# A change to a kernel

A Trainium2 kernel in Tile. Each change is traced through the code before it is run; then its result is given, and at the end why.

## The inputs

From the reference program:

~~~python
D_MODEL = 1024
BATCH = 1
SEQ = 2048
DEPTH = 1
DEC_BATCH = 1
DEC_SEQ = 32
PAST_LEN = 512
CHUNK = 64
D_MIX = D_MODEL
D_POOL = D_MIX // 2
D_HG = D_MIX - D_POOL
POOL_WINDOWS = (2, 4, 8, 16)
N_POOL_GROUPS = len(POOL_WINDOWS)
POOL_GROUP = D_POOL // N_POOL_GROUPS
POOL_HIST = max(POOL_WINDOWS) - 1
HG_HEAD_DIM = 128
HG_HEADS = D_HG // HG_HEAD_DIM
D_IN = D_POOL + 4 * D_HG
D_FF = -(-8 * D_MODEL // (3 * 256)) * 256
EPS = 1e-6
kernel_name = "hymba_pool_hgrn2_stream_step"
_drawn_inputs = setup_inputs
def setup_inputs(seed: int = 0) -> dict:
    key = jax.random.key(seed)
    ks = jax.random.split(key, 20)
    f32 = jnp.float32
    def nrm(k, shape, scale):
        return jax.random.normal(k, shape, f32) * scale
    return {
        "x_prompt": nrm(ks[0], (BATCH, SEQ, D_MODEL), 1.0),
        "x_sample": nrm(ks[1], (DEC_BATCH, DEC_SEQ, D_MODEL), 1.0),
        "cache_pool": nrm(ks[2], (DEPTH, DEC_BATCH, POOL_HIST, D_POOL), 1.0),
        "state_hgrn": nrm(ks[3], (DEPTH, DEC_BATCH, HG_HEADS, HG_HEAD_DIM, HG_HEAD_DIM), 0.5),
        "g_pre_mix": 1.0 + nrm(ks[4], (DEPTH, D_MODEL), 0.05),
        "w_in": nrm(ks[5], (DEPTH, D_MODEL, D_IN), D_MODEL ** -0.5),
        "w_pool": nrm(ks[6], (DEPTH, N_POOL_GROUPS, POOL_GROUP, POOL_GROUP), POOL_GROUP ** -0.5),
        "pool_scale": 1.0 + nrm(ks[7], (DEPTH, D_POOL), 0.05),
        "lb_logits": nrm(ks[8], (DEPTH + 1, D_HG), 0.5),
        "g_hg_norm": 1.0 + nrm(ks[9], (DEPTH, HG_HEAD_DIM), 0.05),
        "w_out": nrm(ks[10], (DEPTH, D_MIX, D_MODEL), D_MIX ** -0.5),
        "g_post_mix": 1.0 + nrm(ks[11], (DEPTH, D_MODEL), 0.05),
        "g_pre_ffn": 1.0 + nrm(ks[12], (DEPTH, D_MODEL), 0.05),
        "w_gate": nrm(ks[13], (DEPTH, D_MODEL, D_FF), D_MODEL ** -0.5),
        "w_up": nrm(ks[14], (DEPTH, D_MODEL, D_FF), D_MODEL ** -0.5),
        "w_down": nrm(ks[15], (DEPTH, D_FF, D_MODEL), D_FF ** -0.5),
        "g_post_ffn": 1.0 + nrm(ks[16], (DEPTH, D_MODEL), 0.05),
    }
def setup_inputs(seed=0):
    import zlib
    import numpy as np
    out = dict(_drawn_inputs(seed))
    spreads = {}
    factors = {}
    for name, (base, spread) in spreads.items():
        noise = np.random.default_rng([zlib.crc32(name.encode()), seed]).standard_normal(out[name].shape)
        drawn = base * np.exp(spread * noise) if base else spread * noise
        out[name] = __import__('jax').numpy.asarray(drawn.astype(out[name].dtype))
    for name, factor in factors.items():
        out[name] = (out[name] * factor).astype(out[name].dtype)
    return out
~~~

## The kernel

This version passes the check below. Parts that the changes do not touch are left out, as marked.

~~~python
from contextlib import ExitStack
import numpy as np
import concourse.bass as bass
import concourse.tile as tile
from concourse import mybir
F32 = mybir.dt.float32
F32R = mybir.dt.float32r
BF16 = mybir.dt.bfloat16
I32 = mybir.dt.int32
AF = mybir.ActivationFunctionType
ALU = mybir.AluOpType
PSUM = bass.MemoryType.PSUM
P = 128
D = 1024
KD = D // P
NH = 4
DFF = 2816
NJ = DFF // P
SEQ = 2048
HALF = 1024
NS = 32
HIST = 15
WINDOWS = (2, 4, 8, 16)
EPS = 1e-6
NWHL = 5
NSB = 4
LOOK = 1
TMAX = HALF + NS
CHUNK = 128
NCH = HALF // CHUNK
C_ID = 0
C_MASK = P
NGRP = 6
C_RC = C_MASK + NGRP * 64
C_END = C_RC + 4 * 16
def shape_constants():
# ... lines 37 to 44 left out
    for lev in (1, 2, 3, 4):
        h = 1 << lev
        tr = t[(t // h) % 2 == 1]
        m.append((s[:, None] // (2 * h) == tr[None, :] // (2 * h)) & ((s[:, None] // h) % 2 == 0))
    for i, mm in enumerate(m):
        c[:, C_MASK + 64 * i:C_MASK + 64 * (i + 1)] = np.tile(mm.astype(np.float32), (1, 4))
    for g, w in enumerate(WINDOWS):
        c[:, C_RC + 16 * g:C_RC + 16 * (g + 1)] = 1.0 / np.minimum(np.arange(16) + 1, w).astype(np.float32)[None, :]
    return c
def MANUAL(nc):
    return {mybir.EngineType.PE}
def body(tc, ins, outs, cst):
    nc = tc.nc
    ctx = ExitStack()
    with ctx:
        CP = ctx.enter_context(tc.tile_pool(name="cp", bufs=1))
        XP = ctx.enter_context(tc.tile_pool(name="xp", bufs=16))
        ZP = ctx.enter_context(tc.tile_pool(name="zp", bufs=20))
        WP = ctx.enter_context(tc.tile_pool(name="wp", bufs=3))
        SP = ctx.enter_context(tc.tile_pool(name="sp", bufs=2))
        MM = ctx.enter_context(tc.tile_pool(name="mm", bufs=4, space=PSUM))
        AX = ctx.enter_context(tc.tile_pool(name="ax", bufs=4, space=PSUM))
        DP = ctx.enter_context(tc.tile_pool(name="dp", bufs=1, space=bass.MemoryType.DRAM))
        def ztile(name, shape=None, dt=F32):
            return ZP.tile(shape or [P, TMAX], dt, tag="z", name=name)
        def xtile(name):
            return XP.tile([P, TMAX], F32R, tag="x", name=name)
        def mmbank(name="mmb"):
            return MM.tile([P, 512], F32, tag="mm", name=name)
        def axbank(name="axb"):
            return AX.tile([P, 512], F32, tag="ax", name=name)
        def small(name, shape, bufs=4, dt=F32):
            return SP.tile(shape, dt, tag=name, name=name, bufs=bufs)
        def t2(name, shape=None):
            return SP.tile(shape or [P, 512], F32, tag="t2", name=name, bufs=5)
        cons = CP.tile([P, C_END], F32, name="cons")
        nc.sync.dma_start(out=cons, in_=cst)
        ident = cons[:, C_ID:C_ID + P]
        x_p = ins["x_prompt"][0]
        x_s = ins["x_sample"][0]
        w_in = ins["w_in"][0]
        w_out = ins["w_out"][0]
        w_gate = ins["w_gate"][0]
        w_up = ins["w_up"][0]
# ... lines 89 to 91 left out
        vec = CP.tile([P, 32], F32, name="vec")
        for ap, r0, n in ((ins["g_pre_mix"], 0, 8), (ins["g_pre_ffn"], 8, 8), (ins["pool_scale"], 16, 4),
                          (ins["lb_logits"], 20, 8), (ins["g_hg_norm"], 28, 1)):
# ... lines 95 to 99 left out
        lbt = CP.tile([P, 5, 4], F32, name="lbt")
        la, lz = vec[:, 20:24], vec[:, 24:28]
        nc.vector.tensor_tensor(lbt[:, 0], la, lz, ALU.max)
        nc.vector.tensor_tensor(lbt[:, 1], la, lbt[:, 0], ALU.subtract)
        nc.vector.tensor_tensor(lbt[:, 2], lz, lbt[:, 0], ALU.subtract)
        nc.scalar.activation(lbt[:, 1:3], lbt[:, 1:3], AF.Exp)
        nc.vector.tensor_tensor(lbt[:, 2], lbt[:, 1], lbt[:, 2], ALU.add)
        nc.vector.reciprocal(lbt[:, 2], lbt[:, 2])
        nc.vector.tensor_tensor(lbt[:, 3], lbt[:, 1], lbt[:, 2], ALU.mult)
        nc.vector.tensor_scalar(lbt[:, 4], lbt[:, 3], -1.0, 1.0, ALU.mult, ALU.add)
        lb, oml = lbt[:, 3], lbt[:, 4]
        gpm = CP.tile([P, D], F32, name="gpm")
        gpf = CP.tile([P, D], F32, name="gpf")
        nhalf = CP.tile([P, 4], F32, name="nhalf")
        nc.gpsimd.memset(nhalf, -0.5)
        wpool = CP.tile([P, 4, P], F32, name="wpool")
        hist = CP.tile([P, 4, 16], F32, name="hist")
        shist = CP.tile([P, 4, 16], F32, name="shist")
        attn = [CP.tile([P, 4, P], F32, name=f"attn{i}") for i in range(2)]
        cmp_ = [CP.tile([P, 4, 32], F32, name=f"cmp{i}") for i in range(2)]
        cmps = CP.tile([32, 1, 32], F32, name="cmps")
        for tl in attn + cmp_ + [cmps]:
            nc.gpsimd.memset(tl, 0.0)
        nc.vector.memset(hist, 0.0)
        state = [CP.tile([P, P], F32, name=f"state{h}") for h in range(NH)]
        x1d = DP.tile([SEQ + NS, D], F32, name="x1d")
        def late_constants():
            nc.sync.dma_start(out=gpm, in_=ins["g_post_mix"][0:1, :].broadcast_to([P, D]))
            nc.sync.dma_start(out=gpf, in_=ins["g_post_ffn"][0:1, :].broadcast_to([P, D]))
            nc.sync.dma_start(out=wpool, in_=ins["w_pool"][0].rearrange("g c d -> c g d"))
            cachet = ztile("cachet", [HIST, 512])
            nc.sync.dma_start(out=cachet, in_=ins["cache_pool"][0, 0])
            cps = axbank("cps")
            for g in range(4):
                nc.tensor.transpose(cps[:, 16 * g:16 * g + HIST], cachet[:, g * P:(g + 1) * P], ident[0:HIST, 0:HIST])
            nc.vector.tensor_copy(shist[:, :, 0:HIST], cps[:, 0:64].rearrange("p (g t) -> p g t", g=4)[:, :, 0:HIST])
        class Pace:
            t = 0.0
            tasks = []
        def tick(ns):
            Pace.t += ns
        def mm(out, l, r, start, stop, ns):
            nc.tensor.matmul(out, l, r, start=start, stop=stop)
            Pace.t += ns
        def rcost(n):
            return max(107.0, n / 2.4 + 2.5)
        class Task:
            def __init__(self, gen, delay=0.0, after=None):
                self.gen, self.ready, self.after, self.done = gen, Pace.t + delay, after, False
                Pace.tasks.append(self)
            def step(self):
                try:
                    self.ready = Pace.t + next(self.gen)
                except StopIteration:
                    self.done = True
                    Pace.tasks.remove(self)
            def finish(self):
                if self.after is not None and not self.after.done:
                    self.after.finish()
                while not self.done:
                    self.step()
        def poll():
            for tk in list(Pace.tasks):
                if tk.done or (tk.after is not None and not tk.after.done):
                    continue
                if tk.ready <= Pace.t:
                    tk.step()
        def split(raw, zslot=False):
            pool, tag, kw = (ZP, "z", {}) if zslot else (WP, "whl", {"bufs": NWHL})
            hi = pool.tile([P, KD * P], F32R, tag=tag, name="whi", **kw)
            lo = pool.tile([P, KD * P], F32R, tag=tag, name="wlo", **kw)
            nc.scalar.copy(hi, raw)
            nc.gpsimd.tensor_tensor(lo, raw, hi.bitcast(F32), ALU.subtract)
            return raw, hi, lo
        def load_cols(w, c0, zslot=False):
            raw = WP.tile([P, KD * P], F32, tag="wraw", name="wraw")
            nc.sync.dma_start(out=raw.rearrange("p (k c) -> p k c", c=P), in_=w[:, c0:c0 + P].rearrange("(k p) c -> p k c", p=P))
            return split(raw, zslot)
        def load_rows2(w, k, c0):
            raw = WP.tile([P, 2 * 512], F32, tag="wraw", name="wrow")
            nc.sync.dma_start(out=raw.rearrange("p (k c) -> p k c", c=512),
                              in_=w[k * P:(k + 2) * P, c0:c0 + 512].rearrange("(k p) c -> p k c", p=P))
            return split(raw)
        def load_down(j, rawz):
            raw = ztile("wdr", [P, D]) if rawz else WP.tile([P, D], F32, tag="wraw", name="wdr")
            nc.sync.dma_start(out=raw, in_=w_down[j * P:(j + 1) * P, :])
            return split(raw, True)
        class Stream:
            items = []
            got = []
            used = 0
        def want(fn):
            Stream.items.append(fn)
        def ahead(n):
            while len(Stream.got) < min(n, len(Stream.items)):
                Stream.got.append(Stream.items[len(Stream.got)]())
        def take():
            i = Stream.used
            Stream.used += 1
            ahead(i + 1 + LOOK)
            r = Stream.got[i]
            Stream.got[i] = None
            return r
        def gemm_cols(w, act, n0, n1, ps):
            _, hi, lo = w
            n = n1 - n0
            cnt = 3 * len(act)
            i = 0
            for k, (ah, al) in enumerate(act):
                wh, wl = hi[:, k * P:(k + 1) * P], lo[:, k * P:(k + 1) * P]
                for a, b in ((wh, ah), (wh, al), (wl, ah)):
                    mm(ps[:, 0:n], a, b[:, n0:n1], i == 0, i == cnt - 1, rcost(n))
                    i += 1
                poll()
        def rms_stats(src, r):
            st = small("st", [P, 3], bufs=8)
            junk = SP.tile([P, D], BF16, tag="junk", name="junk", bufs=1)
            nc.scalar.activation(junk[0:r], src, AF.Square, accum_out=st[0:r, 0:1])
            nc.gpsimd.tensor_scalar(st[0:r, 1:2], st[0:r, 0:1], 1.0 / D, EPS, ALU.mult, ALU.add)
            nc.gpsimd.tensor_tensor(st[0:r, 2:3], st[0:r, 1:2], nhalf[0:r, 0:1], ALU.pow)
            return st[0:r, 2:3]
        def to_channels(tiles, dst, gcol, col0):
            for k in range(KD):
                ps = axbank("tps")
                for i, xn in enumerate(tiles):
                    nc.tensor.transpose(ps[:, i * P:(i + 1) * P], xn[:, k * P:(k + 1) * P], ident)
                    tick(107)
                n = P * len(tiles)
                hi, lo = dst[k]
                nc.scalar.activation(hi[:, col0:col0 + n], ps[:, 0:n], AF.Copy, scale=gcol[:, k:k + 1])
                nc.vector.scalar_tensor_tensor(lo[:, col0:col0 + n], ps[:, 0:n], gcol[:, k:k + 1],
                                               hi[:, col0:col0 + n].bitcast(F32), ALU.mult, ALU.subtract)
                yield 700.0
        def sample_to_channels(xn, dst, gcol, raw):
            ps = axbank("stps")
            for k in range(KD):
                nc.tensor.transpose(ps[:, k * NS:(k + 1) * NS], xn[0:NS, k * P:(k + 1) * P], ident[0:NS, 0:NS])
                tick(60)
            nc.vector.tensor_tensor(raw, ps[:, 0:KD * NS].rearrange("p (k t) -> p k t", t=NS),
                                    gcol.unsqueeze(2).broadcast_to([P, KD, NS]), ALU.mult)
            for k in range(KD):
                hi, lo = dst[k]
                nc.scalar.copy(hi[:, HALF:TMAX], raw[:, k])
                nc.vector.tensor_tensor(lo[:, HALF:TMAX], raw[:, k], hi[:, HALF:TMAX].bitcast(F32), ALU.subtract)
        def sample_sum(dst, ps, nq):
            nc.vector.tensor_copy(dst, ps[0:32, :])
            for q in range(1, nq):
                nc.vector.tensor_tensor(dst, ps[32 * q:32 * q + 32, :], dst, ALU.add)
        def sample_mm(ps, i, n, l, r):
            q = i % 4
            mm(ps[32 * q:32 * q + 32, :], l, r, i < 4, i >= n - 4, 215.0)
        COL_Q, COL_F, COL_I, COL_G = 512, 1024, 1536, 2048
        KORDER = [4, 5, 6, 7, 2, 3, 0, 1]
        class Half:
            pass
        def make_half(B):
            S = Half()
            S.B = B
            S.T = TMAX if B else HALF
            S.tok0 = HALF if B else 0
            S.blocks = [(0, 352), (352, 704), (704, 1056)] if B else [(0, 512), (512, 1024)]
            S.lead = [(0, 256), (256, 512), (512, 784), (784, 1056)] if B else S.blocks
            if B:
                S.groups = [[0]] + [[j, j + 1] for j in range(1, 19, 2)] + [[19, 20, 21]]
            else:
                S.groups = [[j, j + 1, j + 2] for j in range(0, 18, 3)] + [[18, 19], [20, 21]]
            return S
        def front_norm(S, tg):
            if S.hT is None:
                S.hT = [(xtile(f"hThi{k}"), xtile(f"hTlo{k}")) for k in range(KD)]
                if S.B:
                    S.hsr = SP.tile([P, KD, NS], F32, tag="hs", name="hsr", bufs=1)
                    S.ysr = SP.tile([P, KD, NS], F32, tag="ysr", name="ysr", bufs=1)
            xs = []
            for i in range(4):
                xt = ztile("xt", [P, D])
                r0 = S.tok0 + (tg * 4 + i) * P
                nc.sync.dma_start(out=xt, in_=x_p[r0:r0 + P, :])
                r = rms_stats(xt, P)
                nc.vector.tensor_scalar(xt, xt, r, None, ALU.mult)
                xs.append(xt)
            xq = None
            if S.B and tg == 1:
                xq = ztile("xts", [NS, D])
                nc.sync.dma_start(out=xq, in_=x_s)
                r = rms_stats(xq, NS)
                nc.vector.tensor_scalar(xq, xq, r, None, ALU.mult)
            yield 7000.0
            yield from to_channels(xs, S.hT, g_pre, tg * 512)
            if xq is not None:
                sample_to_channels(xq, S.hT, g_pre, S.hsr)
        def front_loads(S):
            for tg in range(2):
                for k in range(0, KD, 2):
                    want(lambda k=k: load_rows2(w_in, k, COL_I))
            for h in range(NH):
                for c in (COL_F, COL_Q, COL_G):
                    want(lambda c=c, h=h: load_cols(w_in, c + h * P))
            for g in (3, 2, 1, 0):
                want(lambda g=g: load_cols(w_in, g * P))
            for tg in range(2):
                for dh in range(2):
                    for ki in range(0, KD, 2):
                        want(lambda ki=ki, dh=dh: load_rows2(w_out, KORDER[ki], dh * 512))
            for j in S.groups[0] + S.groups[1]:
                pass
        def values(S, tg):
            va, vb = ztile("va", [P, 2, 512]), ztile("vb", [P, 2, 512])
            S.vt += [va[:, 0], va[:, 1], vb[:, 0], vb[:, 1]]
            smp = S.B and tg == 1
            pss = [mmbank("vps") for _ in range(4)]
            sps = axbank("vsps") if smp else None
            for k in range(0, KD, 2):
                raw, hi, lo = take()
                for kk in range(2):
                    ah, al = S.hT[k + kk]
                    cs = slice(kk * 512, kk * 512 + 512)
                    for i in range(4):
                        ts = slice((tg * 4 + i) * P, (tg * 4 + i + 1) * P)
                        for n, (a, b) in enumerate(((ah, hi), (ah, lo), (al, hi))):
                            mm(pss[i], a[:, ts], b[:, cs], k + kk == 0 and n == 0, k + kk == KD - 1 and n == 2, rcost(512))
                        poll()
                    if smp:
                        sample_mm(sps, k + kk, KD, S.hsr[:, k + kk, :], raw[:, cs])
            for i in range(4):
                if i % 2:
                    nc.vector.tensor_copy(S.vt[tg * 4 + i], pss[i])
                else:
                    nc.scalar.copy(S.vt[tg * 4 + i], pss[i])
            if smp:
                S.vs = small("vs", [NS, 512], bufs=1)
                sample_sum(S.vs, sps, 4)
        def head_products(S, h):
            H = Half()
# ... lines 334 to 362 left out
            S.hgrn = task
        def put_y(S, k, cols, raw):
            hi, lo = S.y[k]
            nc.scalar.copy(hi[:, cols], raw)
            nc.vector.tensor_tensor(lo[:, cols], raw, hi[:, cols].bitcast(F32), ALU.subtract)
        def hgrn(S, H, h):
            B, T = S.B, S.T
# ... lines 370 to 375 left out
            if B:
                blks.append((NCH, 0, gb[1][0:32, 384:480]))
            def group(goff, src, pick):
                for c, j, out in blks:
                    c0 = c * P + 32 * j
                    mm(out[:, goff:goff + 16], k_t[:, c0:c0 + 32], pick(src[:, c0:c0 + 32]), True, True, 34.0)
            def half_of(L):
                return lambda ap: ap.rearrange("p (a two l) -> p a two l", two=2, l=L)[:, :, 1, :]
            toff = 0
            def merge(m, tcur):
                nonlocal toff
                L = 1 << m
# ... lines 388 to 398 left out
            def masked(dst, bank, col0, nch, r):
                bv = bank[0:r, col0:col0 + 96 * nch].rearrange("p (c x) -> p c x", x=96)
                for i in range(NGRP):
# ... lines 402 to 406 left out
                    else:
                        L = 1 << (i - 1)
# ... lines 409 to 412 left out
            STEP = 2600.0
# ... lines 414 to 457 left out
            def out_stage(ops, nch, r):
                st = small("ost", [P, 3, 4], bufs=4)
                junk = SP.tile([P, D], BF16, tag="junk", name="junk", bufs=1)
                for c in range(nch):
                    nc.scalar.activation(junk[0:r, 0:P], ops[0:r, c * P:(c + 1) * P], AF.Square, accum_out=st[0:r, 0, c:c + 1])
                nc.gpsimd.tensor_scalar(st[0:r, 1, 0:nch], st[0:r, 0, 0:nch], 1.0 / P, EPS, ALU.mult, ALU.add)
                nc.gpsimd.tensor_tensor(st[0:r, 2, 0:nch], st[0:r, 1, 0:nch], nhalf[0:r, 0:nch], ALU.pow)
                on = t2("on", [P, 4, P])
                nc.vector.tensor_tensor(on[0:r, 0:nch], ops[0:r, 0:nch * P].rearrange("p (c v) -> p c v", v=P),
                                        st[0:r, 2, 0:nch].unsqueeze(2).broadcast_to([r, nch, P]), ALU.mult)
                return on
            def back(on, nch, r):
                yps = axbank("yps")
                for c in range(nch):
                    nc.tensor.transpose(yps[:, c * r:(c + 1) * r], on[0:r, c, :], ident[0:r, 0:r])
                    tick(107)
                return yps
# ... lines 475 to 540 left out
        def vs_of(S):
            return S.vs
        def pool_products(S, g):
            e_t = ztile("e_t")
            es = small("es", [P, 48], bufs=2) if S.B else None
            nc.vector.tensor_copy(e_t[:, 0:HIST], hist[:, g, 0:HIST])
            w = take()
            for n0, n1 in S.blocks:
                ps = mmbank()
                gemm_cols(w, S.hT, n0, n1, ps)
                m = min(n1, HALF) - n0
                nc.scalar.copy(e_t[:, HIST + n0:HIST + n0 + m], ps[:, 0:m])
                if n1 > HALF:
                    nc.vector.tensor_copy(es[:, HIST:HIST + NS], ps[:, m:m + NS])
            S.pool = Task(pool_mix(S, g, e_t, es), 8500.0, after=S.pool)
            pool_window(S, g, e_t, es)
        def pool_window(S, g, e_t, es):
            w = WINDOWS[g]
            def window(src, L, bufs, d, first):
                cur, lev = src, 1
                n = HIST + L
# ... lines 562 to 581 left out
        def pool_mix(S, g, e_t, es):
# ... lines 583 to 592 left out
            if S.B:
# ... lines 594 to 596 left out
                for src, off, out in ((e_t, HALF, outs[2]), (es, NS, outs[4])):
# ... lines 598 to 600 left out
                    npl = SP.tile([HIST, P], F32, tag="kds", name="npl", bufs=2)
                    nc.vector.tensor_copy(npl, ps[0:HIST, 0:P])
                    nc.sync.dma_start(out=out[0, 0, :, g * P:(g + 1) * P], in_=npl)
            return
            yield
        def project(S, tg):
            smp = S.B and tg == 1
            yms = [ztile("ym", [P, D]) for _ in range(4)]
            yss = ztile("yms", [NS, D]) if smp else None
            for dh in range(2):
                ds = slice(dh * 512, dh * 512 + 512)
                pss = [mmbank("ops") for _ in range(4)]
                sps = axbank("osps") if smp else None
                for ki in range(0, KD, 2):
                    k = KORDER[ki]
                    raw, hi, lo = take()
                    for kk in range(2):
                        ah, al = S.y[k + kk]
                        cs = slice(kk * 512, kk * 512 + 512)
                        for i in range(4):
                            ts = slice((tg * 4 + i) * P, (tg * 4 + i + 1) * P)
                            for n, (a, b) in enumerate(((ah, hi), (ah, lo), (al, hi))):
                                mm(pss[i], a[:, ts], b[:, cs], ki + kk == 0 and n == 0, ki + kk == KD - 1 and n == 2, rcost(512))
                            poll()
                        if smp:
                            sample_mm(sps, ki + kk, KD, S.ysr[:, k + kk, :], raw[:, cs])
                for i in range(4):
                    if i % 2:
                        nc.vector.tensor_copy(yms[i][:, ds], pss[i])
                    else:
                        nc.scalar.copy(yms[i][:, ds], pss[i])
                if smp:
                    sample_sum(yss[:, ds], sps, 4)
            S.post.append(Task(post(S, tg, yms, yss), 0.0, after=S.post[-1] if S.post else None))
        def post(S, tg, yms, yss):
            if S.h2T is None:
                S.h2T = [(xtile(f"h2hi{k}"), xtile(f"h2lo{k}")) for k in range(KD)]
                if S.B:
                    S.hs2 = SP.tile([P, KD, NS], F32, tag="hs", name="hs2", bufs=1)
            def one(ym, xsrc, r, row0):
                xh = [t2("xr") for _ in range(2)]
                for i in range(2):
                    nc.sync.dma_start(out=xh[i][0:r], in_=xsrc[:, i * 512:(i + 1) * 512])
                rs = rms_stats(ym, r)
                nc.vector.scalar_tensor_tensor(ym, ym, rs, gpm[0:r], ALU.mult, ALU.mult)
                for i in range(2):
                    nc.gpsimd.tensor_tensor(ym[:, i * 512:(i + 1) * 512], ym[:, i * 512:(i + 1) * 512], xh[i][0:r], ALU.add)
                nc.sync.dma_start(out=x1d[row0:row0 + r, :], in_=ym)
                rs = rms_stats(ym, r)
                nc.vector.tensor_scalar(ym, ym, rs, None, ALU.mult)
            for i in range(4):
                r0 = S.tok0 + (tg * 4 + i) * P
                one(yms[i], x_p[r0:r0 + P, :], P, r0)
            if yss is not None:
                one(yss, x_s, NS, SEQ)
            yield 15000.0 if yss is None else 17000.0
            yield from to_channels(yms, S.h2T, g_ffn, tg * 512)
            if yss is not None:
                sample_to_channels(yss, S.h2T, g_ffn, S.hs2)
        def ffn_loads(S):
            nlead = 2
            for j in range(NJ):
                for w in (w_gate, w_up):
                    want(lambda w=w, j=j: load_cols(w, j * P, zslot=(j == 1)))
        def gate_up(S, hid, hsm, j, wg, wu, n0, n1):
            n = n1 - n0
            psg = mmbank("psg")
            gemm_cols(wg, S.h2T, n0, n1, psg)
            psu = mmbank("psu")
            gemm_cols(wu, S.h2T, n0, n1, psu)
            sg = t2("sg")
            nc.scalar.activation(sg[:, 0:n], psg[:, 0:n], AF.Silu)
            hr = t2("hr")
            nc.vector.tensor_tensor(hr[:, 0:n], psu[:, 0:n], sg[:, 0:n], ALU.mult)
            hi, lo = hid[j]
            nc.scalar.copy(hi[:, n0:n1], hr[:, 0:n])
            nc.vector.tensor_tensor(lo[:, n0:n1], hr[:, 0:n], hi[:, n0:n1].bitcast(F32), ALU.subtract)
            if n1 > HALF:
                hsm[j] = small("hsm", [P, NS], bufs=4)
                nc.vector.tensor_copy(hsm[j], hr[:, HALF - n0:n])
        def finish(f, r, row0, out):
            xh = [t2("x1r") for _ in range(2)]
            for i in range(2):
                nc.sync.dma_start(out=xh[i][0:r], in_=x1d[row0:row0 + r, i * 512:(i + 1) * 512])
            rs = rms_stats(f[0:r], r)
            for i in range(2):
                ds = slice(i * 512, i * 512 + 512)
                nc.vector.scalar_tensor_tensor(f[0:r, ds], f[0:r, ds], rs, gpf[0:r, ds], ALU.mult, ALU.mult)
                eng = nc.gpsimd if i == 0 else nc.vector
                eng.tensor_tensor(f[0:r, ds], f[0:r, ds], xh[i][0:r], ALU.add)
                nc.sync.dma_start(out=out[:, ds], in_=f[0:r, ds])
        def ffn(S, on_last):
            B = S.B
# ... lines 694 to 696 left out
            for gi, grp in enumerate(S.groups):
                hid, hsm, wd = {}, {}, {}
                last = gi == len(S.groups) - 1
                if gi == 0 and not B:
                    for j in (0, 1):
                        hid[j] = (ztile("hhi", dt=F32R), ztile("hlo", dt=F32R))
                    ws = {}
                    S.post[0].finish()
                    for j in (0, 1):
                        ws[j] = (take(), take())
                        gate_up(S, hid, hsm, j, *ws[j], *S.lead[0])
                    S.post[1].finish()
                    for j in (0, 1):
                        gate_up(S, hid, hsm, j, *ws[j], *S.lead[1])
                    todo = [j for j in grp if j > 1]
                elif gi == 0:
                    hid[0] = (ztile("hhi", dt=F32R), ztile("hlo", dt=F32R))
                    hid[1] = (ztile("hhi", dt=F32R), ztile("hlo", dt=F32R))
                    ws = {}
                    S.post[0].finish()
                    for j in (0, 1):
                        ws[j] = (take(), take())
                        for b in (0, 1):
                            gate_up(S, hid, hsm, j, *ws[j], *S.lead[b])
                    S.post[1].finish()
                    for j in (0, 1):
                        for b in (2, 3):
                            gate_up(S, hid, hsm, j, *ws[j], *S.lead[b])
                    started = {1: (hid[1], hsm[1])}
                    todo = []
                else:
                    todo = []
                    for j in grp:
                        if j in started:
                            hid[j], hsm[j] = started.pop(j)
                        else:
                            todo.append(j)
                for j in todo:
                    wg, wu = take(), take()
                    hid[j] = (ztile("hhi", dt=F32R), ztile("hlo", dt=F32R))
                    if j == (todo[-1] if last else todo[0]):
                        for jj in grp:
                            wd[jj] = load_down(jj, B and not last)
                    for n0, n1 in S.blocks:
                        gate_up(S, hid, hsm, j, wg, wu, n0, n1)
                for jj in grp:
                    if jj not in wd:
                        wd[jj] = load_down(jj, B and not last)
                if last:
                    on_last()
                if acc is None:
                    acc = [ztile("acc", [P, D]) for _ in range(8)]
                for t in range(8):
                    ts = slice(t * P, (t + 1) * P)
                    for dh in range(2):
                        ds = slice(dh * 512, dh * 512 + 512)
                        ps = mmbank("dps")
                        cnt = 3 * len(grp)
                        i = 0
                        for j in grp:
# ... lines 757 to 761 left out
                            poll()
                        if gi == 0:
                            nc.scalar.copy(acc[t][:, ds], ps)
                        else:
                            nc.vector.tensor_tensor(acc[t][:, ds], ps, acc[t][:, ds], ALU.add)
                    if last:
                        r0 = S.tok0 + t * P
                        finish(acc[t], P, r0, outs[0][0, r0:r0 + P, :])
                    if B and t == 0:
                        for j in grp:
                            for dh in range(2):
                                sample_mm(sacc[dh], j, NJ, hsm[j], wd[j][0][:, dh * 512:dh * 512 + 512])
                        if last:
                            facc = WP.tile([NS, D], F32, tag="wraw", name="facc")
                            for dh in range(2):
                                sample_sum(facc[:, dh * 512:dh * 512 + 512], sacc[dh], 4)
                            finish(facc, NS, SEQ, outs[1][0])
        halves = [make_half(False), make_half(True)]
        for S in halves:
            S.hT = S.h2T = S.hgrn = S.pool = S.vs = None
            S.vt, S.post = [], []
            S.y = [None] * KD
            S.d, S.ds = {}, {}
            front_loads(S)
            ffn_loads(S)
        def start_norms(S):
            S.norm = [Task(front_norm(S, 0))]
            S.norm.append(Task(front_norm(S, 1), 0.0, after=S.norm[0]))
        with tc.manual_schedule(engines=MANUAL(nc)):
            start_norms(halves[0])
            for i, S in enumerate(halves):
# ... lines 793 to 801 left out
                for g in (3, 2, 1, 0):
                    pool_products(S, g)
                S.hgrn.finish()
                S.pool.finish()
                for tg in range(2):
                    project(S, tg)
                ffn(S, (lambda: start_norms(halves[1])) if i == 0 else (lambda: None))
SCR = 1024
_OUTS = [((1, SEQ, D), "float32"), ((1, NS, D), "float32"), ((1, 1, HIST, 512), "float32"),
         ((1, 1, NH, P, P), "float32"), ((1, 1, HIST, 512), "float32"), ((1, 1, NH, P, P), "float32")]
def build(inputs):
    import concourse.bacc as _bacc
    nc = _bacc.Bacc("TRN2", target_bir_lowering=False, num_devices=1, dynamic_dma_scratch_size=SCR)
    arrays, args = {}, {}
    for name, a in inputs.items():
        a = np.ascontiguousarray(a)
        arrays[f"in_{name}_dram"] = a
        args[name] = nc.dram_tensor(f"in_{name}_dram", a.shape, mybir.dt.from_np(a.dtype), kind="ExternalInput").ap()
    c = shape_constants()
    arrays["shape_constants"] = c
    cst = nc.dram_tensor("shape_constants", c.shape, F32, kind="ExternalInput").ap()
    outs = [nc.dram_tensor(f"out_{i}_dram", s, mybir.dt.from_np(np.dtype(d)), kind="ExternalOutput").ap()
            for i, (s, d) in enumerate(_OUTS)]
    with tile.TileContext(nc) as tc:
        body(tc, args, outs, cst)
    return nc, arrays
def kernel(**inputs):
    from concourse.bass_utils import run_bass_kernel_spmd as _run
    nc, arrays = build(inputs)
    r = _run(nc, [arrays], core_ids=[0])
    return tuple(r.results[0][f"out_{i}_dram"] for i in range(len(_OUTS)))
~~~

## The check

Each version is built for the chip and then run in the instruction-level simulator with its race detector on. The run must end, and the outputs must be finite and agree with the reference within bounds. A version can fail by a data race, a semaphore race, a deadlock, NaN or inf, wrong values, a read of memory that it has not written, or a refusal by the build. The simulator fills memory that was never written with NaN and refuses most reads of bytes that still belong to an earlier tile. Tile gives a tile its slot at its first write; tiles of one tag take their slots in the order in which the code first writes them, while other ready work may be reordered; a deadlock over slots is found when the kernel is built.

## Change 1, to the kernel above

~~~diff
--- before.py
+++ after.py
@@ -22,9 +22,10 @@
 HIST = 15
 WINDOWS = (2, 4, 8, 16)
 EPS = 1e-6
-NWHL = 5
+NWHL = 4
 NSB = 4
 LOOK = 1
+LOOKRAW = 2
 TMAX = HALF + NS
 CHUNK = 128
 NCH = HALF // CHUNK
@@ -52,7 +53,7 @@
         c[:, C_RC + 16 * g:C_RC + 16 * (g + 1)] = 1.0 / np.minimum(np.arange(16) + 1, w).astype(np.float32)[None, :]
     return c
 def MANUAL(nc):
-    return {mybir.EngineType.PE}
+    return {mybir.EngineType.PE, mybir.EngineType.Activation, mybir.EngineType.DVE, mybir.EngineType.Pool}
 def body(tc, ins, outs, cst):
     nc = tc.nc
     ctx = ExitStack()
@@ -169,36 +170,43 @@
             hi = pool.tile([P, KD * P], F32R, tag=tag, name="whi", **kw)
             lo = pool.tile([P, KD * P], F32R, tag=tag, name="wlo", **kw)
             nc.scalar.copy(hi, raw)
-            nc.gpsimd.tensor_tensor(lo, raw, hi.bitcast(F32), ALU.subtract)
+            nc.vector.tensor_tensor(lo, raw, hi.bitcast(F32), ALU.subtract)
             return raw, hi, lo
-        def load_cols(w, c0, zslot=False):
+        def raw_cols(w, c0):
             raw = WP.tile([P, KD * P], F32, tag="wraw", name="wraw")
             nc.sync.dma_start(out=raw.rearrange("p (k c) -> p k c", c=P), in_=w[:, c0:c0 + P].rearrange("(k p) c -> p k c", p=P))
-            return split(raw, zslot)
-        def load_rows2(w, k, c0):
+            return raw
+        def raw_rows2(w, k, c0):
             raw = WP.tile([P, 2 * 512], F32, tag="wraw", name="wrow")
             nc.sync.dma_start(out=raw.rearrange("p (k c) -> p k c", c=512),
                               in_=w[k * P:(k + 2) * P, c0:c0 + 512].rearrange("(k p) c -> p k c", p=P))
-            return split(raw)
-        def load_down(j, rawz):
+            return raw
+        def raw_down(j, rawz):
             raw = ztile("wdr", [P, D]) if rawz else WP.tile([P, D], F32, tag="wraw", name="wdr")
             nc.sync.dma_start(out=raw, in_=w_down[j * P:(j + 1) * P, :])
-            return split(raw, True)
+            return raw
         class Stream:
             items = []
-            got = []
+            nraw = 0
+            nsplit = 0
             used = 0
-        def want(fn):
-            Stream.items.append(fn)
+        def want(fn, zslot=False):
+            Stream.items.append([fn, zslot])
         def ahead(n):
-            while len(Stream.got) < min(n, len(Stream.items)):
-                Stream.got.append(Stream.items[len(Stream.got)]())
-        def take():
+            its = Stream.items
+            while Stream.nraw < min(n + LOOKRAW, len(its)):
+                its[Stream.nraw][0] = its[Stream.nraw][0]()
+                Stream.nraw += 1
+            while Stream.nsplit < min(n, len(its)):
+                i = Stream.nsplit
+                its[i] = split(*its[i])
+                Stream.nsplit += 1
+        def take(look=LOOK):
             i = Stream.used
             Stream.used += 1
-            ahead(i + 1 + LOOK)
-            r = Stream.got[i]
-            Stream.got[i] = None
+            ahead(i + 1 + look)
+            r = Stream.items[i]
+            Stream.items[i] = None
             return r
         def gemm_cols(w, act, n0, n1, ps):
             _, hi, lo = w
@@ -211,13 +219,18 @@
                     mm(ps[:, 0:n], a, b[:, n0:n1], i == 0, i == cnt - 1, rcost(n))
                     i += 1
                 poll()
-        def rms_stats(src, r):
-            st = small("st", [P, 3], bufs=8)
+        def sumsq(src, r, st):
             junk = SP.tile([P, D], BF16, tag="junk", name="junk", bufs=1)
-            nc.scalar.activation(junk[0:r], src, AF.Square, accum_out=st[0:r, 0:1])
-            nc.gpsimd.tensor_scalar(st[0:r, 1:2], st[0:r, 0:1], 1.0 / D, EPS, ALU.mult, ALU.add)
-            nc.gpsimd.tensor_tensor(st[0:r, 2:3], st[0:r, 1:2], nhalf[0:r, 0:1], ALU.pow)
-            return st[0:r, 2:3]
+            nc.scalar.activation(junk[0:r, 0:src.shape[1]], src, AF.Square, accum_out=st)
+        def rstd_of(st, r, split2=False):
+            if split2:
+                nc.gpsimd.tensor_scalar(st[0:r, 2:3], st[0:r, 1:2], 1.0 / D, st[0:r, 2:3], ALU.mult, ALU.add)
+            else:
+                nc.gpsimd.tensor_scalar(st[0:r, 2:3], st[0:r, 0:1], 1.0 / D, EPS, ALU.mult, ALU.add)
+            nc.gpsimd.tensor_tensor(st[0:r, 3:4], st[0:r, 2:3], nhalf[0:r, 0:1], ALU.pow)
+            return st[0:r, 3:4]
+        def new_stat():
+            return small("st", [P, 4], bufs=16)
         def to_channels(tiles, dst, gcol, col0):
             for k in range(KD):
                 ps = axbank("tps")
@@ -275,34 +288,38 @@
                 xt = ztile("xt", [P, D])
                 r0 = S.tok0 + (tg * 4 + i) * P
                 nc.sync.dma_start(out=xt, in_=x_p[r0:r0 + P, :])
-                r = rms_stats(xt, P)
-                nc.vector.tensor_scalar(xt, xt, r, None, ALU.mult)
-                xs.append(xt)
-            xq = None
+                xs.append((xt, P))
             if S.B and tg == 1:
                 xq = ztile("xts", [NS, D])
                 nc.sync.dma_start(out=xq, in_=x_s)
-                r = rms_stats(xq, NS)
-                nc.vector.tensor_scalar(xq, xq, r, None, ALU.mult)
-            yield 7000.0
+                xs.append((xq, NS))
+            yield 4000.0 if S.B else 0.0
+            rs = []
+            for xt, r in xs:
+                st = new_stat()
+                sumsq(xt, r, st[0:r, 0:1])
+                rs.append(rstd_of(st, r))
+            for (xt, r), q in zip(xs, rs):
+                nc.vector.tensor_scalar(xt, xt, q, None, ALU.mult)
+            xq = xs[4][0] if len(xs) > 4 else None
+            xs = [x for x, _ in xs[:4]]
+            yield 6000.0
             yield from to_channels(xs, S.hT, g_pre, tg * 512)
             if xq is not None:
                 sample_to_channels(xq, S.hT, g_pre, S.hsr)
         def front_loads(S):
             for tg in range(2):
                 for k in range(0, KD, 2):
-                    want(lambda k=k: load_rows2(w_in, k, COL_I))
+                    want(lambda k=k: raw_rows2(w_in, k, COL_I))
             for h in range(NH):
                 for c in (COL_F, COL_Q, COL_G):
-                    want(lambda c=c, h=h: load_cols(w_in, c + h * P))
+                    want(lambda c=c, h=h: raw_cols(w_in, c + h * P))
             for g in (3, 2, 1, 0):
-                want(lambda g=g: load_cols(w_in, g * P))
+                want(lambda g=g: raw_cols(w_in, g * P))
             for tg in range(2):
                 for dh in range(2):
                     for ki in range(0, KD, 2):
-                        want(lambda ki=ki, dh=dh: load_rows2(w_out, KORDER[ki], dh * 512))
-            for j in S.groups[0] + S.groups[1]:
-                pass
+                        want(lambda ki=ki, dh=dh: raw_rows2(w_out, KORDER[ki], dh * 512))
         def values(S, tg):
             va, vb = ztile("va", [P, 2, 512]), ztile("vb", [P, 2, 512])
             S.vt += [va[:, 0], va[:, 1], vb[:, 0], vb[:, 1]]
@@ -607,6 +624,7 @@
             smp = S.B and tg == 1
             yms = [ztile("ym", [P, D]) for _ in range(4)]
             yss = ztile("yms", [NS, D]) if smp else None
+            sts = [new_stat() for _ in range(5 if smp else 4)]
             for dh in range(2):
                 ds = slice(dh * 512, dh * 512 + 512)
                 pss = [mmbank("ops") for _ in range(4)]
@@ -625,51 +643,69 @@
                         if smp:
                             sample_mm(sps, ki + kk, KD, S.ysr[:, k + kk, :], raw[:, cs])
                 for i in range(4):
-                    if i % 2:
-                        nc.vector.tensor_copy(yms[i][:, ds], pss[i])
-                    else:
-                        nc.scalar.copy(yms[i][:, ds], pss[i])
+                    nc.vector.tensor_copy(yms[i][:, ds], pss[i])
+                    sumsq(pss[i], P, sts[i][:, dh:dh + 1])
                 if smp:
                     sample_sum(yss[:, ds], sps, 4)
-            S.post.append(Task(post(S, tg, yms, yss), 0.0, after=S.post[-1] if S.post else None))
-        def post(S, tg, yms, yss):
+                    sumsq(yss[:, ds], NS, sts[4][0:NS, dh:dh + 1])
+                if dh == 0:
+                    for i in range(5 if smp else 4):
+                        r = P if i < 4 else NS
+                        nc.gpsimd.tensor_scalar(sts[i][0:r, 2:3], sts[i][0:r, 0:1], 1.0 / D, EPS, ALU.mult, ALU.add)
+            S.post.append(Task(post(S, tg, yms, yss, sts), 0.0, after=S.post[-1] if S.post else None))
+        def post(S, tg, yms, yss, sts):
             if S.h2T is None:
                 S.h2T = [(xtile(f"h2hi{k}"), xtile(f"h2lo{k}")) for k in range(KD)]
                 if S.B:
                     S.hs2 = SP.tile([P, KD, NS], F32, tag="hs", name="hs2", bufs=1)
-            def one(ym, xsrc, r, row0):
+            its = []
+            for i in range(5 if yss is not None else 4):
+                ym, r = (yms[i], P) if i < 4 else (yss, NS)
+                r0 = S.tok0 + (tg * 4 + i) * P if i < 4 else SEQ
+                xsrc = x_p[r0:r0 + P, :] if i < 4 else x_s
+                its.append((ym, r, r0, xsrc, sts[i], rstd_of(sts[i], r, True)))
+            yield 600.0
+            st2 = []
+            for ym, r, r0, xsrc, st, rs in its:
                 xh = [t2("xr") for _ in range(2)]
                 for i in range(2):
-                    nc.sync.dma_start(out=xh[i][0:r], in_=xsrc[:, i * 512:(i + 1) * 512])
-                rs = rms_stats(ym, r)
-                nc.vector.scalar_tensor_tensor(ym, ym, rs, gpm[0:r], ALU.mult, ALU.mult)
-                for i in range(2):
-                    nc.gpsimd.tensor_tensor(ym[:, i * 512:(i + 1) * 512], ym[:, i * 512:(i + 1) * 512], xh[i][0:r], ALU.add)
-                nc.sync.dma_start(out=x1d[row0:row0 + r, :], in_=ym)
-                rs = rms_stats(ym, r)
-                nc.vector.tensor_scalar(ym, ym, rs, None, ALU.mult)
-            for i in range(4):
-                r0 = S.tok0 + (tg * 4 + i) * P
-                one(yms[i], x_p[r0:r0 + P, :], P, r0)
-            if yss is not None:
-                one(yss, x_s, NS, SEQ)
-            yield 15000.0 if yss is None else 17000.0
+                    ds = slice(i * 512, (i + 1) * 512)
+                    nc.sync.dma_start(out=xh[i][0:r], in_=xsrc[:, ds])
+                    nc.vector.scalar_tensor_tensor(ym[:, ds], ym[:, ds], rs, gpm[0:r, ds], ALU.mult, ALU.mult)
+                    eng = nc.gpsimd if i == 0 else nc.vector
+                    eng.tensor_tensor(ym[:, ds], ym[:, ds], xh[i][0:r], ALU.add)
+                nc.sync.dma_start(out=x1d[r0:r0 + r, :], in_=ym)
+                s2 = new_stat()
+                sumsq(ym, r, s2[0:r, 0:1])
+                st2.append(rstd_of(s2, r))
+                yield 1500.0
+            for i, (ym, r, r0, xsrc, st, rs) in enumerate(its):
+                if i % 2:
+                    nc.scalar.activation(ym, ym, AF.Copy, scale=st2[i])
+                else:
+                    nc.vector.tensor_scalar(ym, ym, st2[i], None, ALU.mult)
+            yield 4000.0
             yield from to_channels(yms, S.h2T, g_ffn, tg * 512)
             if yss is not None:
                 sample_to_channels(yss, S.h2T, g_ffn, S.hs2)
         def ffn_loads(S):
-            nlead = 2
-            for j in range(NJ):
-                for w in (w_gate, w_up):
-                    want(lambda w=w, j=j: load_cols(w, j * P, zslot=(j == 1)))
+            lead = [0, 1]
+            for gi, grp in enumerate(S.groups):
+                last = gi == len(S.groups) - 1
+                todo = lead + [j for j in grp if j not in lead] if gi == 0 else [j for j in grp if j not in lead]
+                for n, j in enumerate(todo):
+                    for w in (w_gate, w_up):
+                        want(lambda w=w, j=j: raw_cols(w, j * P), j == 1)
+                for j in grp:
+                    want(lambda j=j, rz=S.B and not last: raw_down(j, rz), True)
         def gate_up(S, hid, hsm, j, wg, wu, n0, n1):
             n = n1 - n0
             psg = mmbank("psg")
             gemm_cols(wg, S.h2T, n0, n1, psg)
+            sg = t2("sg")
+            nc.scalar.activation(sg[:, 0:n], psg[:, 0:n], AF.Silu)
             psu = mmbank("psu")
             gemm_cols(wu, S.h2T, n0, n1, psu)
-            sg = t2("sg")
-            nc.scalar.activation(sg[:, 0:n], psg[:, 0:n], AF.Silu)
             hr = t2("hr")
             nc.vector.tensor_tensor(hr[:, 0:n], psu[:, 0:n], sg[:, 0:n], ALU.mult)
             hi, lo = hid[j]
@@ -679,10 +715,13 @@
                 hsm[j] = small("hsm", [P, NS], bufs=4)
                 nc.vector.tensor_copy(hsm[j], hr[:, HALF - n0:n])
         def finish(f, r, row0, out):
+            st = new_stat()
             xh = [t2("x1r") for _ in range(2)]
             for i in range(2):
                 nc.sync.dma_start(out=xh[i][0:r], in_=x1d[row0:row0 + r, i * 512:(i + 1) * 512])
-            rs = rms_stats(f[0:r], r)
+            sumsq(f[0:r], r, st[0:r, 0:1])
+            rs = rstd_of(st, r)
+            yield 2200.0
             for i in range(2):
                 ds = slice(i * 512, i * 512 + 512)
                 nc.vector.scalar_tensor_tensor(f[0:r, ds], f[0:r, ds], rs, gpf[0:r, ds], ALU.mult, ALU.mult)
@@ -703,7 +742,7 @@
                     ws = {}
                     S.post[0].finish()
                     for j in (0, 1):
-                        ws[j] = (take(), take())
+                        ws[j] = (take(1 - j), take(1 - j))
                         gate_up(S, hid, hsm, j, *ws[j], *S.lead[0])
                     S.post[1].finish()
                     for j in (0, 1):
@@ -715,7 +754,7 @@
                     ws = {}
                     S.post[0].finish()
                     for j in (0, 1):
-                        ws[j] = (take(), take())
+                        ws[j] = (take(1 - j), take(1 - j))
                         for b in (0, 1):
                             gate_up(S, hid, hsm, j, *ws[j], *S.lead[b])
                     S.post[1].finish()
@@ -734,14 +773,10 @@
                 for j in todo:
                     wg, wu = take(), take()
                     hid[j] = (ztile("hhi", dt=F32R), ztile("hlo", dt=F32R))
-                    if j == (todo[-1] if last else todo[0]):
-                        for jj in grp:
-                            wd[jj] = load_down(jj, B and not last)
                     for n0, n1 in S.blocks:
                         gate_up(S, hid, hsm, j, wg, wu, n0, n1)
                 for jj in grp:
-                    if jj not in wd:
-                        wd[jj] = load_down(jj, B and not last)
+                    wd[jj] = take()
                 if last:
                     on_last()
                 if acc is None:
@@ -766,7 +801,7 @@
                             nc.vector.tensor_tensor(acc[t][:, ds], ps, acc[t][:, ds], ALU.add)
                     if last:
                         r0 = S.tok0 + t * P
-                        finish(acc[t], P, r0, outs[0][0, r0:r0 + P, :])
+                        S.fin.append(Task(finish(acc[t], P, r0, outs[0][0, r0:r0 + P, :])))
                     if B and t == 0:
                         for j in grp:
                             for dh in range(2):
@@ -775,11 +810,11 @@
                             facc = WP.tile([NS, D], F32, tag="wraw", name="facc")
                             for dh in range(2):
                                 sample_sum(facc[:, dh * 512:dh * 512 + 512], sacc[dh], 4)
-                            finish(facc, NS, SEQ, outs[1][0])
+                            S.fin.append(Task(finish(facc, NS, SEQ, outs[1][0])))
         halves = [make_half(False), make_half(True)]
         for S in halves:
             S.hT = S.h2T = S.hgrn = S.pool = S.vs = None
-            S.vt, S.post = [], []
+            S.vt, S.post, S.fin = [], [], []
             S.y = [None] * KD
             S.d, S.ds = {}, {}
             front_loads(S)
@@ -806,6 +841,8 @@
                 for tg in range(2):
                     project(S, tg)
                 ffn(S, (lambda: start_norms(halves[1])) if i == 0 else (lambda: None))
+            for tk in halves[0].fin + halves[1].fin:
+                tk.finish()
 SCR = 1024
 _OUTS = [((1, SEQ, D), "float32"), ((1, NS, D), "float32"), ((1, 1, HIST, 512), "float32"),
          ((1, 1, NH, P, P), "float32"), ((1, 1, HIST, 512), "float32"), ((1, 1, NH, P, P), "float32")]
~~~

### Trace

1. Hunks in order.
- Constants: `NWHL` 5 to 4 (tag "whl"), new `LOOKRAW = 2`. `MANUAL` adds Activation, DVE and Pool to PE.
- Loader: `split` moves its subtract to DVE; raw load and split are separated; `ahead` issues raws (tag "wraw", 3 slots) two items beyond the splits; `take(look)`.
- Statistics: `sumsq`, `rstd_of`, `new_stat` ([P,4], 16 slots of "st").
- `front_norm`: loads, statistics and scaling in separate steps.
- `project`: sums squares from PSUM into `sts`. `post`: many short steps instead of one of 15000.
- `ffn_loads`: down weights join the stream. `gate_up`: Silu before the second gemm. `finish`: a generator holding two "t2" tiles over a yield.
- `ffn`: `take(1 - j)`, `wd[jj] = take()`; `S.fin` tasks drained at the end.

2. Stream order. Half A group 0 is [0,1,2]: wg0 wu0 wg1 wu1 wg2 wu2 d0 d1 d2; `ffn` takes j=0, j=1, then todo [2], then three downs. Half B: wg0 wu0 wg1 wu1 d0, then group [1,2] with todo [2]: wg2 wu2 d1 d2. The last group of B is three pairs, then d19 d20 d21. The orders agree.

3. "whl" with 4 slots. `take` at i splits item i+1, so two items are held, 4 tiles. In the lead, wg0 and wu0 fill the 4; wg1 and wu1 have `zslot` true; the last `take(0)` splits nothing further. wg2 is split only after the second-lead matmuls. That closes here; `head_products` is partly left out and stays unjudged.

4. "wraw". The first `ahead`, with n=2, issues raws 0..3 on 3 slots. Raw 3 waits for raw 0's split, which does not need raw 3, and sync is not a manual engine. In half B's `sample_mm`, raw i+3 waits for PE's read of raw i; split i+1 already has its raw. d19, d20, d21 fill three slots; `facc` is written after their `sample_mm`. No cycle.

5. New statistics. `sts[i][:, dh:dh + 1]` writes columns 0 and 1; after dh=0 Pool writes column 2 from column 0; `rstd_of(..., True)` reads columns 1 and 2 and writes 2, then 3. Each is written before it is read, and the sum is (s0+s1)/D+EPS. DVE and ScalarE both read `pss[i]`: the Trainium skill's PSUM page counts two readers of one bank as a collision, but Tile orders two engines on one bank of a tensor. Pool touches only SBUF. Values are sound.

6. "t2" and "st". In A's last group a tile t costs 12 matmuls, 2.6 us, and a `finish` waits 2.2 us, so usually one is open, two with `facc`: 4 of 5 slots. "st" stays within its 16 slots.

7. z tag in `ffn`. A: 8 acc + 6 hid + 6 down splits = 20. B middle groups: 8 + 4 + 6 = 18. B last: 8 + 6 + 6 = 20. A's last group: 8 + 4 + 4, plus 4 `xt` = 20. Earlier holders are released by earlier code. This holds.

8. In-order engines around `project` and `post`. Question: does a slot wait on ScalarE or DVE now depend on work later in the code? `post(S, 0)` runs by `poll` inside `project(S, 1)`. Its `to_channels` first writes `h2hi{k}`, `h2lo{k}`: 16 "x" tiles in a tag of `bufs=16`. `project` reads `S.y[k + kk]`, hi and lo for 8 k, 16 tiles, until the last matmuls of tg=1, dh=1.

9. Where the 16 y tiles lie is in left-out lines, so count from the printed ones. Large pools: x 16 x 4224 = 67,584 B, z 20 x 4224 = 84,480 B, wraw 12,288, whl 20,480 in the earlier version, t2 10,240: 195,072 B. cons 2304, gpm/gpf 8192, wpool 2048, attn 4096, state 2048, junk 2048, hs/ysr 2048, vs 2048 bring 219,904 B out of 229,376 active. Under 9.5 KB remains, so at most two more 4 KB tiles fit elsewhere; y must be in x and z almost entirely.

10. How many of them can be in z? In the earlier version post[0] yields 15000 after its first step. One dh pass is 8*4*3*215.8 = 20.7 us. k=0 comes near 16.2 us of pace, and with 428 ticks and polls 647 apart each k takes about 1.7 us; k=7 comes near 28 us, after the dh=0 evacuation. So the four tg=0 `ym` were still live when the four tg=1 `ym` were first written, PE being in code order. If z had held all 16 y, those copies would have waited for transposes behind dh=1 matmuls that themselves needed the banks. As that version passes, y in z is at most 12, so roughly four y tiles (two at the very least, if two fit elsewhere) occupy x.

11. Consequence before: the last h2T pairs waited for those y tiles, but only on ScalarE and DVE, which could run other work; the transposes sat in "ax" banks and PE went on to finish `project`.

12. After the change. post[0] steps: 0.65, 1.3, then four items 1.9 apart, scaling near 9, k=0 near 13.5, k=7 near 25, still well inside the 41 us of tg=1. At the last k, `nc.scalar.activation(hi[:, col0:col0 + n], ...)` needs an x slot that a y tile holds until the final dh=1 matmuls. ScalarE now keeps code order. Behind it in its queue are the `nc.scalar.copy(hi, raw)` splits for the remaining `take()` calls of dh=1. PE cannot reach its last matmul without those weights, and the y tile is not released without that matmul. The circle is closed: ScalarE waits for PE, PE for ScalarE. In half B, the same pattern returns.

13. Check of escape routes. `take` looks only one split ahead, so w_out items of dh=1 cannot all be split before k=7; "whl" has four slots in any case. `S.pool.finish()` precedes `project`, so y is complete but not released. Nothing printed delays `post` past `project`.

14. Weighing. Stream order, statistics and z counts hold. The one fault is a slot cycle brought by putting ScalarE and DVE into code order. It rests on a pool count rather than on the left-out y allocation, so some doubt remains. The forecast is a deadlock found at build.

Verdict before the run: it deadlocks (chance of passing: 27 in 100).

### Result

The version deadlocked.

~~~text
DeadlockException: Deadlock detected!
Tile whi_13901 (needed by I-13903, InstTensorCopy from kernel.py::172) is waiting for a slot of tag 'whl' of pool 'wp' (bufs=4); all of that tag's slots are held by whi_13757, whi_13895, wlo_13758, wlo_13896.
Tile wraw_14261 (needed by I-14262, InstDMACopy from kernel.py::177) is waiting for a slot of tag 'wraw' (without tag= or offset=, a tile's tag is its name) of pool 'wp' (bufs=3); all of that tag's slots are held by wraw_13755, wraw_13893, wraw_14083.
Tile psg_14019 (needed by I-14020, InstMatmult from kernel.py::143) is waiting for a slot of tag 'mm' of pool 'mm' (bufs=4); all of that tag's slots are held by psg_13907, psg_13963, psu_13934, psu_13990.
If the tiles on a line above must be live at the same time, raise bufs= for their tag or give some of them another tag.
  line 867, in kernel: nc, arrays = build(inputs)
  line 862, in build: with tile.TileContext(nc) as tc:
~~~

## Trying a fix

The trace missed this: step 3 counts two weight pairs, but `take(), take()` leaves three split. From the group of 3 and 4 in half B, `wg` is whi_13757/wlo_13758 and `wu` whi_13895/wlo_13896, filling "whl". The second `take` puts the next pair's copy, whi_13901, on ScalarE before any Silu of this j. That copy needs `wg` free, which takes all three blocks of `S.blocks`. The first two blocks fill the four "mm" banks; psg_14019 waits for a Silu behind the copy. ScalarE in `MANUAL` closes the circle. The two blocks of half A just fit four banks. The wraw_14261 line only follows. A repair must issue the look-ahead split where only the last block's `wg` reads precede it; extra "whl" slots would cost SBUF that step 9 shows to be scarce.

~~~diff
--- before.py
+++ after.py
@@ -772,7 +772,9 @@
                             todo.append(j)
                 for j in todo:
-                    wg, wu = take(), take()
+                    wg, wu = take(), take(0)
                     hid[j] = (ztile("hhi", dt=F32R), ztile("hlo", dt=F32R))
                     for n0, n1 in S.blocks:
+                        if n1 == S.T:
+                            ahead(Stream.used + 1)
                         gate_up(S, hid, hsm, j, wg, wu, n0, n1)
                 for jj in grp:
~~~

The next split now follows the earlier blocks' Silus and multiplies, so the last block finds banks, its first gemm frees `wg`, and the split proceeds. "whl" stays at four; the stream order, SBUF total and z count of 20 in the last group stay as before. Downs still split one item ahead. What remains is a fault hidden later in half B, in `finish` with `facc` on "t2" or in values never yet compared. A pass is likelier than not. Chance of passing: 77 in 100.

The patched version passed the check.

The run confirms that the patch cures the fault, though it was not run on a chip. It gives up an overlap where the next item is a down weight, whose tiles are in "z": that split no longer starts before a column's first blocks. A split into "whl" had no free slot there in any case. The phrase "where only the last block's `wg` reads precede it" is false: `ahead(Stream.used + 1)` stands before those reads, and they follow. Step 9 already counts five "whl" slots and leaves almost 9.5 KB, so it does not rule out the six that three pairs need, at 4 KB more; tiles of left-out lines are not in that count.

## Why change 1 failed

The rule, which comes from the code and the message: in a fixed order, a write must not wait for a slot whose release needs work queued behind that write. Before the change `NWHL = 5` gave the next `hi` a fifth slot. Only its `lo` subtract, on Pool, had to wait, and with neither Pool nor ScalarE in `MANUAL` the Silu was not held.

On a chip. The build stops while the instructions are being ordered, so no program exists and nothing reaches a chip.

The trace in hindsight. The forecast of a deadlock was right, but by a wrong cause. Step 3 let the real one go: "two items are held, 4 tiles" is false where a second column's pair follows in the same group. It tested only the lead and a group with one todo column.

Step 12's circle over "x" tiles is not in the message, which names the tags whl, wraw and mm. ScalarE, in code order, had already passed the `post` of both halves when the build stopped in the `ffn` of half B, so "The circle is closed" is false. The patched version leaves `post` and the "x" tag as they were, and it passed. Steps 9 to 13 rested on the y allocation in left-out lines.

Step 10's "each k takes about 1.7 us" is false too. `self.ready = Pace.t + next(self.gen)` reads `Pace.t` before the transposes tick, so 700 has passed by the next poll and each k takes 428 + 647, about 1.08 us. In the earlier version k=0 then falls on poll 25 and k=7 on poll 32, the last of dh=0 and before its evacuation, so "y in z is at most 12" does not follow. In step 12, k=7 comes near 21 us, not 25. Step 14 repeats the error with "The one fault is a slot cycle" of y tiles.

To carry over. When an engine is put into code order or a slot count is cut, count the slots needed by every look-ahead write queued on that engine before the evacuation that frees PE's banks, in the loop with the most blocks as well as the lead.
